# Earlier placement of the first head group's value and bonus products relative to its triangular inverse in the RWKV mixer

A Trainium2 kernel in Tile, reviewed for correctness before it was run.

## The reference

~~~python
import jax, jax.numpy as jnp
from jax import lax
import numpy as np
D_MODEL = 2048
BATCH = 1
SEQ = 256
DEPTH = 1
MIX_WIDTH = D_MODEL
POOL_WIDTH = MIX_WIDTH // 2
RWKV_WIDTH = MIX_WIDTH - POOL_WIDTH
POOL_WINDOWS = (2, 4, 8, 16)
N_POOL_GROUPS = len(POOL_WINDOWS)
POOL_GROUP = POOL_WIDTH // N_POOL_GROUPS
HEAD_SIZE = 64
N_RWKV_HEADS = RWKV_WIDTH // HEAD_SIZE
D_DECAY_LORA = 64
D_AAA_LORA = 64
D_MV_LORA = 32
D_GATE_LORA = 160
D_FF = 4 * D_MODEL
D_PLE = 256
NORM_EPS = 1e-6
GN_EPS = 64e-5
SHIFT_WIDTH = 3 * RWKV_WIDTH + D_DECAY_LORA + D_AAA_LORA + D_GATE_LORA
IN_WIDTH = POOL_WIDTH + SHIFT_WIDTH
kernel_name = "hymba_pool_rwkv7_hybrid"
def rms_norm(x, g):
    xf = x.astype(jnp.float32)
    y = xf * lax.rsqrt(jnp.mean(xf * xf, axis=-1, keepdims=True) + NORM_EPS)
    return (y * g.astype(jnp.float32)).astype(x.dtype)
def token_shift(z, mu):
    zf = z.astype(jnp.float32)
    z_prev = jnp.pad(zf, ((0, 0), (1, 0), (0, 0)))[:, :-1]
    return zf + (z_prev - zf) * mu.astype(jnp.float32)
def causal_multiscale_pool(u):
    B, T, _ = u.shape
    uf = u.astype(jnp.float32).reshape(B, T, N_POOL_GROUPS, POOL_GROUP)
    cs = jnp.cumsum(uf, axis=1)
    t = jnp.arange(T)
    outs = []
    for gi, win in enumerate(POOL_WINDOWS):
        c = cs[:, :, gi]
        lagged = jnp.pad(c, ((0, 0), (win, 0), (0, 0)))[:, :T]
        cnt = jnp.minimum(t + 1, win).astype(jnp.float32)[None, :, None]
        outs.append((c - lagged) / cnt - uf[:, :, gi])
    return jnp.stack(outs, axis=2)
def wkv7_scan(r, decay, k, v, a_vec, b_vec):
    B, T, H, N = r.shape
    xs = tuple(jnp.swapaxes(z, 0, 1) for z in (r, decay, k, v, a_vec, b_vec))
    def step(S, inp):
        r_t, w_t, k_t, v_t, a_t, b_t = inp
        sa = jnp.einsum('bhij,bhj->bhi', S, a_t)
        S = S * w_t[:, :, None, :] + sa[..., None] * b_t[:, :, None, :] + v_t[..., None] * k_t[:, :, None, :]
        y = jnp.einsum('bhij,bhj->bhi', S, r_t)
        return S, y
    S0 = jnp.zeros((B, H, N, N), jnp.float32)
    _, y = lax.scan(step, S0, xs)
    return jnp.swapaxes(y, 0, 1)
def rwkv7_time_mix(zr, zk, zv, zw, za, zg, zvr, v_first, w0, w_up, a0, a_up, g_up,
                   v0, v_up, k_k, k_a, r_k, gn_g, gn_b):
    f32 = jnp.float32
    B, T, _ = zr.shape
    H, N = N_RWKV_HEADS, HEAD_SIZE
    r = zr
    k = zk
    v = zv
    w = -jax.nn.softplus(-(w0.astype(f32) + jnp.tanh(zw) @ w_up.astype(f32))) - 0.5
    decay = jnp.exp(-jnp.exp(w))
    a = jax.nn.sigmoid(a0.astype(f32) + za @ a_up.astype(f32))
    g = jax.nn.sigmoid(zg) @ g_up.astype(f32)
    if zvr is None:
        v_first = v
    else:
        v = v + (v_first - v) * jax.nn.sigmoid(v0.astype(f32) + zvr @ v_up.astype(f32))
    hs = lambda z: z.reshape(B, T, H, N)
    kk = hs(k * k_k.astype(f32))
    kk = kk / jnp.maximum(jnp.linalg.norm(kk, axis=-1, keepdims=True), 1e-12)
    k = k * (1.0 + (a - 1.0) * k_a.astype(f32))
    r_h, k_h, v_h, a_h = hs(r), hs(k), hs(v), hs(a)
    y = wkv7_scan(r_h, hs(decay), k_h, v_h, -kk, kk * a_h)
    mu = jnp.mean(y, axis=-1, keepdims=True)
    var = jnp.mean(jnp.square(y - mu), axis=-1, keepdims=True)
    y = (y - mu) * lax.rsqrt(var + GN_EPS) * gn_g.astype(f32).reshape(H, N) + gn_b.astype(f32).reshape(H, N)
    y = y + jnp.sum(r_h * k_h * r_k.astype(f32), axis=-1, keepdims=True) * v_h
    return y.reshape(B, T, RWKV_WIDTH) * g, v_first
def setup_inputs(seed: int = 0) -> dict:
    key = jax.random.key(seed)
    ks = iter(jax.random.split(key, 40))
    f32 = jnp.float32
    def nrm(shape, scale):
        return jax.random.normal(next(ks), shape, f32) * scale
    def unif(shape, lo, hi):
        return jax.random.uniform(next(ks), shape, f32, minval=lo, maxval=hi)
    L, Lm1, D, R = DEPTH, DEPTH - 1, D_MODEL, RWKV_WIDTH
    return {
        "x": nrm((BATCH, SEQ, D), 1.0),
        "p": nrm((DEPTH, BATCH, SEQ, D_PLE), 1.0),
        "attn_norm": 1.0 + nrm((L, D), 0.02),
        "w_in": nrm((L, D, IN_WIDTH), D ** -0.5),
        "mu_shift": unif((L, SHIFT_WIDTH), 0.0, 1.0),
        "w_vres_dn": nrm((Lm1, D, D_MV_LORA), D ** -0.5),
        "mu_vres": unif((Lm1, D_MV_LORA), 0.0, 1.0),
        "v0": nrm((Lm1, R), 0.5),
        "v_up": nrm((Lm1, D_MV_LORA, R), D_MV_LORA ** -0.5),
        "pool_w": nrm((L, N_POOL_GROUPS, POOL_GROUP, POOL_GROUP), POOL_GROUP ** -0.5),
        "pool_scale": 0.5 + nrm((L, POOL_WIDTH), 0.1),
        "w0": unif((L, R), -4.0, 1.0),
        "w_up": nrm((L, D_DECAY_LORA, R), D_DECAY_LORA ** -0.5),
        "a0": nrm((L, R), 0.3),
        "a_up": nrm((L, D_AAA_LORA, R), D_AAA_LORA ** -0.5),
        "g_up": nrm((L, D_GATE_LORA, R), D_GATE_LORA ** -0.5),
        "k_k": 0.85 + nrm((L, R), 0.05),
        "k_a": 1.0 + nrm((L, R), 0.05),
        "r_k": nrm((L, N_RWKV_HEADS, HEAD_SIZE), 0.1),
        "gn_g": 1.0 + nrm((L, R), 0.02),
        "gn_b": nrm((L, R), 0.02),
        "w_out": nrm((L, MIX_WIDTH, D), MIX_WIDTH ** -0.5),
        "mlp_norm": 1.0 + nrm((L, D), 0.02),
        "w_ffn_up": nrm((L, D, D_FF), D ** -0.5),
        "w_ffn_down": nrm((L, D_FF, D), D_FF ** -0.5),
        "ple_norm": 1.0 + nrm((L, D), 0.02),
        "w_ple_gate": nrm((L, D, D), D ** -0.5),
        "w_ple_proj": nrm((L, D_PLE, D), D_PLE ** -0.5),
        "final_norm": 1.0 + nrm((D,), 0.02),
    }
def reference(x, p, attn_norm, w_in, mu_shift, w_vres_dn, mu_vres, v0, v_up, pool_w, pool_scale,
              w0, w_up, a0, a_up, g_up, k_k, k_a, r_k, gn_g, gn_b, w_out, mlp_norm, w_ffn_up,
              w_ffn_down, ple_norm, w_ple_gate, w_ple_proj, final_norm):
    B, T, _ = x.shape
    R = RWKV_WIDTH
    o_w = 3 * R
    o_a = o_w + D_DECAY_LORA
    o_g = o_a + D_AAA_LORA
    v_first = None
    for i in range(DEPTH):
        h = rms_norm(x, attn_norm[i])
        if i == 0:
            z = h @ w_in[0]
        else:
            z = h @ jnp.concatenate([w_in[i], w_vres_dn[i - 1]], axis=1)
        z_pool = z[..., :POOL_WIDTH]
        zs = token_shift(z[..., POOL_WIDTH:IN_WIDTH], mu_shift[i])
        zvr = None if i == 0 else token_shift(z[..., IN_WIDTH:], mu_vres[i - 1])
        d = causal_multiscale_pool(z_pool)
        pool_out = jnp.einsum('btgc,gcd->btgd', d, pool_w[i].astype(jnp.float32)).reshape(B, T, POOL_WIDTH)
        pool_out = pool_out * pool_scale[i].astype(jnp.float32)
        rwkv_out, v_first = rwkv7_time_mix(
            zs[..., :R], zs[..., R:2 * R], zs[..., 2 * R:o_w], zs[..., o_w:o_a], zs[..., o_a:o_g], zs[..., o_g:],
            zvr, v_first, w0[i], w_up[i], a0[i], a_up[i], g_up[i],
            None if i == 0 else v0[i - 1], None if i == 0 else v_up[i - 1],
            k_k[i], k_a[i], r_k[i], gn_g[i], gn_b[i])
        mix = jnp.concatenate([pool_out, rwkv_out], axis=-1).astype(x.dtype)
        x = x + mix @ w_out[i]
        h2 = rms_norm(x, mlp_norm[i])
        x = x + jnp.square(jax.nn.relu(h2 @ w_ffn_up[i])) @ w_ffn_down[i]
        gate = jax.nn.sigmoid(rms_norm(x, ple_norm[i]) @ w_ple_gate[i])
        x = x + gate * (p[i] @ w_ple_proj[i])
    return rms_norm(x, final_norm)
_drawn_inputs = setup_inputs
def setup_inputs(seed=0):
    import zlib
    import numpy as np
    out = dict(_drawn_inputs(seed))
    spreads = {}
    factors = {'attn_norm': 3.654,
     'k_k': 47.686,
     'k_a': 2.773,
     'gn_g': 155.484,
     'gn_b': 165.842,
     'mlp_norm': 10.407,
     'ple_norm': 200.0,
     'final_norm': 20.332,
     'p': 8.0,
     'pool_scale': 6.216,
     'w_ple_gate': 8.0,
     'w_ple_proj': 8.0}
    for name, (base, spread) in spreads.items():
        noise = np.random.default_rng([zlib.crc32(name.encode()), seed]).standard_normal(out[name].shape)
        drawn = base * np.exp(spread * noise) if base else spread * noise
        out[name] = __import__('jax').numpy.asarray(drawn.astype(out[name].dtype))
    for name, factor in factors.items():
        out[name] = (out[name] * factor).astype(out[name].dtype)
    return out
~~~

## The kernel before

This version passed the check below.

Parts that the change does not touch are left out, as marked.

~~~python
import math
from contextlib import ExitStack
import concourse.bass as bass
import concourse.tile as tile
from concourse import mybir
from concourse._compat import with_exitstack
from concourse.masks import make_identity, make_upper_triangular
F32 = mybir.dt.float32
F32R = mybir.dt.float32r
AF = mybir.ActivationFunctionType
ALU = mybir.AluOpType
AX = mybir.AxisListType
PSUM = bass.MemoryType.PSUM
T = 256
D = 2048
NK = D // 128
FF = 8192
NORM_EPS = 1e-6
GN_EPS = 64e-5
WDEC = math.exp(-0.5)
WINDOWS = (2, 4, 8, 16)
NSPLIT = 2
PARAM_COLS = {}
# ... lines 24 to 32 left out
NPAR = _o
# ... lines 34 to 53 left out
):
    nc = tc.nc
    const = ctx.enter_context(tc.tile_pool(name="const", bufs=1))
    wp = ctx.enter_context(tc.tile_pool(name="wp", bufs=3))
    act = ctx.enter_context(tc.tile_pool(name="act", bufs=1))
    psm = ctx.enter_context(tc.tile_pool(name="psm", bufs=4, space=PSUM))
    rctx = ctx.enter_context(ExitStack())
    mixc = rctx.enter_context(tc.tile_pool(name="mixc", bufs=1))
    psr = rctx.enter_context(tc.tile_pool(name="psr", bufs=4, space=PSUM))
    def mm_bank(name):
        return psm.tile([128, 512], F32, tag="mm", name=name)
    def rw_bank(name):
        return psr.tile([128, 512], F32, tag="rw", name=name)
# ... lines 67 to 70 left out
    par_sb = const.tile([128, NPAR], F32, name="par_sb")
# ... lines 72 to 75 left out
    eps_n = const.tile([128, 1], F32, name="eps_n")
    nc.vector.memset(eps_n, NORM_EPS)
    warm = const.tile([128, 1], F32, name="warm")
    nc.scalar.activation(warm, eps_n, AF.Sqrt)
    eps_g = const.tile([128, 1], F32, name="eps_g")
    nc.vector.memset(eps_g, GN_EPS)
    ident = const.tile([128, 128], F32, name="ident")
    make_identity(nc, ident)
    ones = mixc.tile([128, 128], F32, name="ones")
    nc.vector.memset(ones, 1.0)
    jsum = mixc.tile([128, 128], F32, name="jsum")
    cmask = mixc.tile([128, 128], F32, name="cmask")
    rmask = mixc.tile([128, T], F32, name="rmask")
    sbd = [mixc.tile([128, 4, 128], F32, name=f"sbd{i}") for i in range(2)]
# ... lines 90 to 93 left out
    cen = mixc.tile([128, 128], F32, name="cen")
    jhead = mixc.tile([128, 32], F32, name="jhead")
# ... lines 96 to 104 left out
    edge = mixc.tile([128, 4, 16], F32, name="edge")
# ... lines 106 to 109 left out
    wband = mixc.tile([128, 4, 272], F32, name="wband")
# ... lines 111 to 120 left out
    omu = mixc.tile([128, m1 - m0], F32, name="omu")
    oka = mixc.tile([128, 8], F32, name="oka")
# ... lines 123 to 128 left out
    def load_raw(src, n, name):
# ... lines 130 to 133 left out
        if own:
            raw = fp.tile([128, 1024], F32, tag="raw2", bufs=3, name=f"raw_{name}")
        else:
            raw = wp.tile([128, 1024], F32, tag="raw", name=f"raw_{name}")
        nc.sync.dma_start(raw[:, 0:n], src)
        return raw
    def split_w(raw, name, after=None):
        wh = wp.tile([128, 1024], F32R, tag="wh", name=f"wh_{name}")
        wl = wp.tile([128, 1024], F32R, tag="wl", name=f"wl_{name}")
        with tc.high_priority(20000):
            for a in range(2):
                with tc.issue_after(after.ins) if after is not None else ExitStack():
                    nc.scalar.activation(wh[:, a * 512 : (a + 1) * 512], raw[:, a * 512 : (a + 1) * 512], AF.Copy)
            low = behind.get(f"{name} low")
            with tc.issue_after(low.ins) if low is not None else ExitStack():
                nc.vector.tensor_tensor(wl, raw, wh.bitcast(F32), op=ALU.subtract)
# ... lines 150 to 167 left out
    def gemm_cols(src, acts, name, consume, hooks=()):
# ... lines 169 to 190 left out
        consume(banks)
    behind = {}
    def gemm_toks(src, acts, name, consume, kps=None, hooks=()):
        banks = [mm_bank(f"{name}_b{i}") for i in range(2)]
        kps = list(range(src.shape[0])) if kps is None else kps
        hooks = dict(hooks)
        for i, kp in enumerate(kps):
            if kp in hooks:
                hooks[kp]()
            raw = load_raw(src[kp].rearrange("p a n -> p (a n)"), 1024, f"{name}_{kp}")
            halves = split_w(raw, f"{name}_{kp}", behind.get(f"{name}_{kp}"))
            for part in range(2):
                for a in range(2):
# ... lines 204 to 206 left out
                    for tt in range(2):
                        ts_ = slice(tt * 128, (tt + 1) * 128)
                        if part:
                            last = i == len(kps) - 1 and a == 1
# ... lines 211 to 249 left out
    def a8(slot, name, dt=F32):
        return act.tile([128, 2048], dt, tag=f"a{slot}", name=name)
    def rms_stat(srcs, name):
        s4 = const.tile([128, 2, 2], F32, tag="s4", bufs=2, name=f"s4_{name}")
        for tt in range(2):
            for hf in range(2):
                junk = fp.tile([128, 1024], F32, tag="junk", bufs=1, name=f"junk_{name}{tt}{hf}")
                nc.scalar.activation(
                    junk, srcs[tt][:, hf * 1024 : (hf + 1) * 1024], AF.Square, accum_out=s4[:, tt, hf : hf + 1]
                )
        ss = const.tile([128, 2], F32, tag="ss", bufs=2, name=f"ss_{name}")
        nc.vector.tensor_tensor(ss, s4[:, :, 0], s4[:, :, 1], op=ALU.add)
        return ss
    def rms_inv(ss, name):
        rs = const.tile([128, 2], F32, tag="rs", bufs=2, name=f"rs_{name}")
# ... lines 265 to 272 left out
    rp = rctx.enter_context(tc.tile_pool(name="rp", bufs=1))
    def e4(tag):
        return rp.tile([128, 4, T], F32, tag=tag, name=f"{tag}_t")
    hsel_f = rp.tile([128, 4, 128], F32, tag="BKt", name="hsel_f")
# ... lines 277 to 279 left out
    hsel = mixc.tile([128, 4, 128], F32R, name="hsel")
# ... lines 281 to 283 left out
    def shift_evac(dst, src, mu_ap, omu_ap):
        nc.scalar.activation(dst, src, AF.Copy, scale=omu_ap)
        return nc.vector.scalar_tensor_tensor(
            dst[:, 1:T], src[:, 0 : T - 1], mu_ap, dst[:, 1:T], op0=ALU.mult, op1=ALU.add
        )
    wag_banks = [mm_bank(f"wag_b{i}") for i in range(2)]
    xq = [rp.tile([128, 2, 4, T], F32, tag="AR", bufs=2, name=f"xq{i}") for i in range(2)]
# ... lines 291 to 296 left out
    def squares(q):
        sq = rp.tile([128, 4, T], F32, tag=f"q{q}", name=f"sqx{q}")
# ... lines 299 to 305 left out
    def load_wag(tag, k0, n):
        wr = rp.tile([128, n, 288], F32, tag=tag, name=f"wag{k0}")
# ... lines 308 to 310 left out
    def wag_prod(k0, n):
        th, tl = halves_tags[0]
        halves_tags.reverse()
        wh, wl = (rp.tile([128, n, 288], F32R, tag=tg, name=f"wag{hl}{k0}") for tg, hl in ((th, "h"), (tl, "l")))
# ... lines 315 to 318 left out
        for k in range(k0, k0 + n):
            h, l = hT(k)
            nc.vector.scalar_tensor_tensor(l, xt(k), col("attn_norm", k), h.bitcast(F32), op0=ALU.mult, op1=ALU.subtract)
        nc.vector.tensor_tensor(wl, wr, wh.bitcast(F32), op=ALU.subtract)
        for part in range(2):
# ... lines 324 to 381 left out
    rs1 = const.tile([128, 2], F32, tag="rs", bufs=2, name="rs_n1")
# ... lines 383 to 385 left out
    zf = mixc.tile([128, 3, T], F32, name="zf")
    zwa, zg, zg2 = zf[:, 0], zf[:, 1], zf[0:64, 2]
    def wag_out():
        wagS = rp.tile([128, 576], F32, tag="SC", bufs=2, name="wagS")
# ... lines 390 to 406 left out
    def z_product(i, tag, mu_name, gi, stage="a0"):
        box = []
        def consume(banks):
            if stage == "a0":
                zt = a8(0, f"{tag}{gi}s")[:, 0:1024].rearrange("p (a n) -> p a n", a=2)
            else:
                zt = rp.tile([128, 2, 512], F32, tag=stage, name=f"{tag}{gi}s")
# ... lines 414 to 417 left out
        def turn():
# ... lines 419 to 429 left out
            if (tag, gi) == ("zr", 1):
                behind["zp0_2 low"] = moved
            return dst
        gen = queued(gemm_toks(w_in[i + gi], hT, f"{tag}{gi}", consume))
# ... lines 434 to 438 left out
    def pair_tile(tag, name, **kw):
        t_ = rp.tile([128, 2, 512], F32R, tag=tag, name=name, **kw)
        return t_[:, 0, :], t_[:, 1, :]
    def block_sum(src, name, consume):
        s = flat(src)
        for hf in range(2):
            b = rw_bank("bsum")
            nc.tensor.matmul(b, jsum, s[:, hf * 512 : (hf + 1) * 512], start=True, stop=True)
            consume(hf, b)
    def prod3(o, lh, ll, rh, rl, first=True, last=True):
        nc.tensor.matmul(o, lh, rh, start=first, stop=False, skip_group_check=True)
# ... lines 450 to 456 left out
    def rwkv_lora(gi):
        raw = rp.tile([128, 512], F32, tag="tF", name=f"wa{gi}")
# ... lines 459 to 461 left out
        def products(half):
            pair = rw_bank("lw"), rw_bank("la")
            for j in range(2):
                p = half * 2 + j
                for bk, r in zip(pair, (slice(0, 64), slice(64, 128))):
                    nc.tensor.matmul(
                        bk[:, j * T : (j + 1) * T], raw[r, p * 128 : (p + 1) * 128], zwa[r],
# ... lines 469 to 486 left out
        for p in range(4):
            nc.vector.tensor_tensor_scan(cs[:, p, :], rmask, sg[:, p, :], 0.0, op0=ALU.mult, op1=ALU.add)
        P = e4("tA")
        nc.scalar.activation(P, cs, AF.Exp, scale=-WDEC)
        pc = rp.tile([128, 4, 4], F32, tag="pc", bufs=2, name=f"pc{gi}")
# ... lines 492 to 494 left out
    def rwkv_k(gi, st, zk):
# ... lines 496 to 500 left out
        EI = e4("tC")
# ... lines 502 to 517 left out
        for half in range(2):
# ... lines 519 to 524 left out
            for j in range(2):
                p = half * 2 + j
                with tc.high_priority(30000):
                    nc.vector.scalar_tensor_tensor(
                        kkn[:, p, :], zk[:, p, :], col("k_k", 4 * gi + p), b[:, j * T : (j + 1) * T], op0=ALU.mult, op1=ALU.mult
                )
        for p in range(4):
            nc.scalar.activation(
                k2[:, p, :], aa[:, p, :], AF.Identity, scale=col("k_a", 4 * gi + p), bias=oka[:, 4 * gi + p : 4 * gi + p + 1]
            )
        nc.vector.tensor_tensor(k2, k2, zk, op=ALU.mult)
        AR = rp.tile([128, 4, 4, 2, 64], F32, tag="AR", bufs=2, name=f"AR{gi}")
        BK = rp.tile([128, 4, 4, 2, 64], F32, tag="BK", name=f"BK{gi}")
# ... lines 538 to 541 left out
        bb = e4("tF")
        nc.vector.tensor_tensor(bb, kkn, aa, op=ALU.mult)
        nc.vector.tensor_tensor(slot(BK, 0), v3(bb), v3(EI), op=ALU.mult)
        nc.vector.tensor_tensor(slot(BK, 1), v3(k2), v3(EI), op=ALU.mult)
        nc.vector.scalar_tensor_tensor(
            slot(AR, 0)[:, :, 1:64], v3(kkn)[:, :, 1:64], -1.0, v3(P)[:, :, 0:63], op0=ALU.mult, op1=ALU.mult
        )
        nc.vector.tensor_scalar_mul(slot(AR, 0)[:, :, 0:1], v3(kkn)[:, :, 0:1], -1.0)
        st.update(k2=k2, AR=AR, BK=BK)
    def rwkv_r(gi, st, zr):
        P, AR, k2 = st["P"], st["AR"], st["k2"]
        nc.vector.tensor_tensor(
            AR.rearrange("p a c i t -> p (a c) i t")[:, :, 1, :],
            zr.rearrange("p a (c t) -> p (a c) t", t=64),
            P.rearrange("p a (c t) -> p (a c) t", t=64),
            op=ALU.mult,
        )
        rk = yb(gi, 0)
        for p in range(4):
            nc.vector.scalar_tensor_tensor(
                rk[:, p, :], zr[:, p, :], col("r_k", 4 * gi + p), k2[:, p, :], op0=ALU.mult, op1=ALU.mult
            )
        st["rk"] = rk
    def rwkv_scores(gi, st, cs=(0, 1, 2, 3)):
        AR, BK = st["AR"], st["BK"]
        if 0 in cs:
            st["SC"] = rp.tile([128, 2, 4, 8, 64], F32, tag="SC", bufs=2, name=f"SC{gi}")
        SC = st["SC"]
        cm = cmask.rearrange("s (k t) -> s k t", k=2)
        for c in cs:
# ... lines 572 to 582 left out
            for e in range(2):
                nc.vector.tensor_tensor(
                    SC[:, :, c].rearrange("s k (p e) t -> s k p e t", e=2)[:, :, :, e, :],
                    bks[e].rearrange("s (p k t) -> s k p t", k=2, t=64),
                    cm.unsqueeze(2).to_broadcast([128, 2, 4, 64]), op=ALU.mult,
                )
    def rwkv_sources(gi, st):
# ... lines 590 to 595 left out
        BKt = rp.tile([128, 3, 4, 128], F32, tag="BKt", name=f"BKt{gi}")
# ... lines 597 to 599 left out
                nc.tensor.transpose(b[:, p * 128 : (p + 1) * 128], BK[:, p, c].rearrange("p i t -> p (i t)"), ident)
            nc.scalar.activation(BKt[:, c].rearrange("s p j -> s (p j)"), b, AF.Copy)
        st["BKt"] = BKt
    def inverse(gi, st):
        SC = st["SC"]
        SCu = SC[:, 0].rearrange("s c h t -> s (c h) t")
        tags = ("tB", "tD", "tE") if gi else ("q0", "q1", "q2")
        AT, X, tmp = (
            rp.tile([128, 32, 32], F32, tag=tg, name=f"{nm}{gi}") for nm, tg in zip(("AT", "X", "tmp"), tags)
        )
        for q in range(2):
            r = slice(q * 32, q * 32 + 32)
            nc.scalar.activation(tmp[r], SCu[r, :, q * 32 : q * 32 + 32], AF.Copy)
        nc.scalar.activation(tmp[64:128], tmp[0:64], AF.Copy)
        W = X[:, 0:16]
        nc.gpsimd.memset(W, 0.0)
        for i in range(2):
            r = slice(i * 64, i * 64 + 64)
            nc.gpsimd.memset(W[r].rearrange("u j t -> u (j t)")[:, i::34], 1.0)
        yield
        nc.vector.transpose(AT.rearrange("u s t -> u t s"), tmp.rearrange("s u t -> s t u"))
        yield
        while gi and "u" not in behind:
            yield
        with tc.issue_after(behind["u"].ins) if gi else ExitStack():
            nc.scalar.activation(tmp[64:96], SCu[0:32, :, 32:64], AF.Copy)
        st["A12"] = tmp[64:96]
        for k in range(31):
            n, m = k // 2 + 1, 31 - k
            t_ = X.rearrange("u j t -> u (j t)")[:, 512 : 512 + n * m].rearrange("u (j t) -> u j t", t=m)
            held = {(1, 11): "state1", (1, 16): "state2"}.get((gi, k))
            while held and held not in behind:
                yield
            with tc.issue_after(behind[held].ins) if held else ExitStack():
                nc.vector.tensor_tensor(
                    t_, W[:, 0:n, k : k + 1].to_broadcast([128, n, m]),
                    AT[:, k, k + 1 : 32].unsqueeze(1).to_broadcast([128, n, m]), op=ALU.mult,
                )
            nc.vector.tensor_tensor(W[:, 0:n, k + 1 : 32], W[:, 0:n, k + 1 : 32], t_, op=ALU.add)
            yield
        T1G = rp.tile([96, 32, 32], F32, tag=tags[0], name=f"T1G{gi}")
        for i in range(2):
            nc.vector.transpose(T1G[64:96].rearrange("t u j -> t j u")[:, i::2], W[i * 64 : i * 64 + 32])
            yield
        for i in range(2):
            nc.vector.tensor_copy(tmp[0:64, i::2, :], W[i * 64 : i * 64 + 64])
            yield
        for hf in range(2):
            h = slice(hf * 16, hf * 16 + 16)
            nc.vector.transpose(X[0:64].rearrange("j u t -> j t u")[:, h], tmp[0:64].rearrange("u j t -> u t j")[:, h])
            yield
        for q in range(2):
            r = slice(q * 32, q * 32 + 32)
            nc.scalar.activation(SCu[r, :, q * 32 : q * 32 + 32], X[r], AF.Copy)
        st["T1G"] = T1G
        yield
    def rwkv_merge(gi, st):
        SC, T1G = st["SC"], st["T1G"]
        SCu = SC[:, 0].rearrange("s c h t -> s (c h) t")
        A12 = st["A12"]
        def block_products(name, left, right, place):
            b = rw_bank(name)
            for q in range(16):
                u = slice(2 * q, 2 * q + 2)
                nc.tensor.matmul(
                    b[q % 2 * 64 : q % 2 * 64 + 64, q // 2 * 64 : q // 2 * 64 + 64], left(u), right(u),
                    start=q < 2, stop=True, skip_group_check=True,
                )
            for r in range(4):
                src = b[r * 32 : r * 32 + 32].rearrange("t (m j) -> t m j", j=64)[:, :, r % 2 * 32 : r % 2 * 32 + 32]
                with tc.high_priority(30000):
                    nc.scalar.activation(place[:, r::4], src, AF.Copy)
        def two(t_):
            return t_.rearrange("u b j -> u (b j)")
        block_products("gm", lambda u: two(A12[:, u]), lambda u: two(T1G[64:96, u]), T1G[32:64])
        fill(4.19 if gi else 1.52)
        block_products("qm", lambda u: two(T1G[32:64, u]), lambda u: SCu[32:64, u, 32:64], SCu[0:32, :, 32:64])
    def rwkv_values(gi, st, zv):
        uvs = [rp.tile([128, 2, 8, 64], F32, tag=f"q{i}", name=f"UV{gi}_{i}") for i in range(2)]
        UV = [uvs[c // 2][:, c % 2] for c in range(4)]
        for tt in range(2):
            b = rw_bank("vt")
            for p in range(4):
                nc.tensor.matmul(b[:, p * 128 : (p + 1) * 128], zv[:, p, tt * 128 : (tt + 1) * 128], cen, start=True, stop=True)
            for i in range(2):
                with tc.high_priority(30000):
                    nc.scalar.activation(flat3(UV[2 * tt + i])[64:128], b[i * 64 : (i + 1) * 64, :], AF.Copy)
        bon = st["rk"]
        bf, vf = flat(bon), flat(zv)
        block_sum(
            st["rk"], f"rk{gi}",
            lambda hf, b: nc.vector.tensor_tensor(
                bf[:, hf * 512 : (hf + 1) * 512], b, vf[:, hf * 512 : (hf + 1) * 512], op=ALU.mult
            ),
        )
        st["UV"] = UV
    def rwkv_core(gi, st, started=None):
        AR, pc, SC, BKt, UV = st["AR"], st["pc"], st["SC"], st["BKt"], st["UV"]
        YT = yb(gi, 1)
        Rs = rp.tile([64, 2, 8, 64], F32, tag="q2", name=f"R{gi}")
        yss = rp.tile([128, 2, 8, 64], F32, tag="q3", name=f"ys{gi}")
        ARs = e4("tE" if gi else "tA").rearrange("j a t -> j (a t)")[:, 0:768]
        ARs = ARs.rearrange("j (q c i t) -> j q c i t", q=2, c=3, i=2)
        for i in range(2):
            nc.gpsimd.tensor_copy(ARs[:, :, :, 1 - i], AR[:, 1::2, 1:4, i])
        heads = (0, 2, 1, 3, 4, 6, 5, 7)
        def half(h, y):
            r = 64 if (h // 2 % 2 == 1) != y else 0
            return slice(r, r + 64)
        def two_halves(dst, b, y):
            d = flat3(dst).rearrange("s (q r x) -> s q r x", q=2, r=2)
            v = b.rearrange("s (q r x) -> s q r x", q=2, r=2)
            for r in range(2):
                copied = nc.scalar.activation(d[:, :, r], v[half(2 * r, y), :, r], AF.Copy)
            return copied
        def direct(b, c, h):
            nc.tensor.matmul(
                b[half(h, False), h * 64 : h * 64 + 64], SC[64:128, 0, c, h, :], UV[c][64:128, h, :],
                start=h in (0, 2), stop=c == 0, skip_group_check=True,
            )
        b = rw_bank("rym")
        for h in heads:
            direct(b, 0, h)
        for c in range(4):
            cur, nxt = sbd[c % 2], sbd[(c + 1) % 2]
# ... lines 725 to 731 left out
            R = Rs[:, c % 2]
            with tc.high_priority(30000):
                copied = two_halves(R, b, False)
            if (gi, c) == (0, 0):
                behind["zv1_2"] = copied
            if 0 < c < 3:
                for e in range(2):
                    r = slice(e * 64, e * 64 + 64)
                    with tc.high_priority(30000):
                        nc.vector.tensor_tensor(
                            nxt[r, :, r], cur[r, :, r], pc[r, :, c : c + 1].to_broadcast([64, 4, 64]), op=ALU.mult
                        )
            fill(1.59 if gi else 1.14)
# ... lines 745 to 754 left out
            if (gi, c) == (0, 0):
                behind["zv1_3"] = behind["u"] = copied
            if c == 0 and started is not None:
                with tc.issue_after(copied.ins):
                    started()
            fill(0.72 if gi else 0.86)
            if c < 3:
# ... lines 762 to 768 left out
                for e in range(2):
                    r = slice(e * 64, e * 64 + 64)
                    with tc.high_priority(30000):
                        if c == 0:
# ... lines 773 to 775 left out
                if gi == 0 and c:
                    behind[f"state{c}"] = added
            for h in heads:
                nc.tensor.matmul(
# ... lines 780 to 788 left out
            if c < 3:
                fill(1.07 if gi else 1.61)
        return YT, st["rk"], yss
    def rwkv_norm1(gi, YT, bon, yss):
        norm1 = group_norm(gi, 1, yss[:, 1])
# ... lines 794 to 798 left out
    def group_norm(gi, tt, ysb):
        with tc.high_priority(25000):
            vs = rp.tile([128, 8], F32, tag="gv", bufs=2, name=f"gv{gi}{tt}")
            sq = rp.tile([128, 8, 64], F32, tag="sq", name=f"sqy{gi}{tt}")
# ... lines 803 to 805 left out
            nc.vector.reciprocal(vs, vs)
            nc.vector.tensor_tensor(ysb, ysb, vs.unsqueeze(2).to_broadcast([128, 8, 64]), op=ALU.mult)
        return ysb
    def group_out(gi, tt, ysb, YT):
# ... lines 810 to 817 left out
    def rwkv_out(gi, YT, bon, mg):
        raw = rp.tile([128, 768], F32, tag="gu", name=f"gu{gi}")
# ... lines 820 to 828 left out
        for j in range(2):
            for half in range(2):
                r = slice(half * 32, half * 32 + 32)
                nc.tensor.matmul(
                    banks[half][:, j * T : (j + 1) * T], raw[r, 512 + j * 128 : 640 + j * 128], zg2[r],
                    start=False, stop=True, skip_group_check=True,
                )
        for half in range(2):
            hs = slice(half * 512, (half + 1) * 512)
            nc.vector.tensor_tensor(yf[:, hs], yf[:, hs], flat(bon)[:, hs], op=ALU.add)
            nc.vector.tensor_tensor(yf[:, hs], yf[:, hs], banks[half], op=ALU.mult)
            split_sb(mg[:, hs], mg[:, 1024 + half * 512 : 1536 + half * 512], yf[:, hs])
    def pool_in(i, banks):
        zt = rp.tile([128, 2, 512], F32, tag="zr" if i else "zk", name=f"zt{i}")
# ... lines 843 to 846 left out
    def pool_chunk(i, zt):
        ds_ = []
        for wi in range(2):
# ... lines 850 to 852 left out
            for ct in range(2):
                c = slice(wi * 256 + ct * 128, wi * 256 + ct * 128 + 128)
                nc.tensor.matmul(
                    bank[:, ct * T : ct * T + 144], zt[:, 0, c], wband[:, g, 0:144],
# ... lines 857 to 866 left out
    def pool_weights(i):
        praw = load_raw(pool_w[i].rearrange("p w k n -> p (w k n)"), 1024, f"pw{i}")
        t_ = rp.tile([128, 2, 2, 512], F32R, tag="AR", bufs=2, name=f"pws{i}")
# ... lines 870 to 872 left out
    def pool_mix(i, ds_, pws):
        mp = a8(1 + i, f"mp{i}", F32R)
        with tc.high_priority(30000):
            for wi in range(2):
# ... lines 877 to 882 left out
                for ct in range(2):
# ... lines 884 to 887 left out
                    nc.vector.scalar_tensor_tensor(
                        mp[:, 1024 + j * T : 1024 + (j + 1) * T], src, col("pool_scale", 2 * g + ct), h_ap.bitcast(F32),
                        op0=ALU.mult, op1=ALU.subtract,
                    )
        return mp
    z_zk0 = z_product(4, "zk", "mu_k", 0)
    z_zr0 = z_product(2, "zr", "mu_r", 0)
    z_zv0 = z_product(6, "zv", "mu_v", 0)
    z_zk1 = z_product(4, "zk", "mu_k", 1)
    z_zr1 = z_product(2, "zr", "mu_r", 1)
    pool = []
    p_zp0 = queued(gemm_toks(w_in[0], hT, "zp0", pool.append))
    z_zv1 = z_product(6, "zv", "mu_v", 1, "zr")
    p_zp1 = queued(gemm_toks(w_in[1], hT, "zp1", lambda banks: pool.append(pool_in(1, banks))))
    head()
    head_norm()
    fill(0.00)
    wag_out()
    early.close()
    zk0 = z_zk0(1.33)
    fill(2.45)
    st0 = rwkv_lora(0)
    rwkv_k(0, st0, zk0)
    rwkv_r(0, st0, z_zr0())
    fill(9.54)
    rwkv_scores(0, st0)
    beside += [inverse(0, st0), 1.69, 0.0]
    rwkv_sources(0, st0)
    zv0 = z_zv0()
    fill(0.25)
    st1 = rwkv_lora(1)
    rwkv_k(1, st1, z_zk1(1.33))
    rwkv_r(1, st1, z_zr1())
    run(beside.pop(0) if beside else ())
    beside.clear()
    rwkv_values(0, st0, zv0)
    make_bands()
    fill(8.39)
    rwkv_scores(1, st1)
    fill(0.00)
    rwkv_merge(0, st0)
    beside += [inverse(1, st1), 0.50, 0.0]
    fill(3.06)
    def first_pool():
        pool[0] = pool_in(0, pool[0])
    core0 = rwkv_core(0, st0, first_pool)
    mg0 = a8(0, "mg0", F32R)
    rwkv_out(0, *rwkv_norm1(0, *core0), mg0)
    rwkv_sources(1, st1)
    finish(p_zp0)
    ds0 = pool_chunk(0, pool[0])
    pws0 = pool_weights(0)
    zv1 = z_zv1()
    fill(2.66)
    mixes = [pool_mix(0, ds0, pws0), None]
    run(beside.pop(0) if beside else ())
    beside.clear()
    rwkv_merge(1, st1)
    rwkv_values(1, st1, zv1)
    xr = [a8(3 + tt, f"x{tt}") for tt in range(2)]
    for tt in range(2):
        nc.sync.dma_start(xr[tt], x[tt * 128 : (tt + 1) * 128, :])
    def mix(k):
        m, j = mixes[k // 4], k % 4
        return m[:, j * T : (j + 1) * T], m[:, 1024 + j * T : 1024 + (j + 1) * T]
    def residual(banks, n):
# ... lines 954 to 958 left out
    o_a = [
        queued(gemm_toks(w_out[n], mix, f"o{n}a", lambda banks, n=n: residual(banks, n), (4, 5, 0, 1))) for n in range(4)
    ]
    fill(0.92)
# ... lines 963 to 976 left out
    fp = ctx.enter_context(tc.tile_pool(name="fp", bufs=1))
    psw = ctx.enter_context(tc.tile_pool(name="psw", bufs=2, space=PSUM))
    def wide_bank(name):
        return psw.tile([128, 2, 512], F32, tag="wide", name=name)
    def gemm_wide(src, acts, name, consume, first=None):
        for half in range(2):
            bank = wide_bank(f"{name}_w{half}")
            for kq in range(4):
# ... lines 985 to 987 left out
                for a, (wh, wl) in enumerate(split_w(raw, f"{name}{half}_{kq}")):
                    for b in range(2):
                        k = kq * 4 + 2 * a + b
                        hl = acts(k)
                        cs = [slice(b * 256 + ct * 128, b * 256 + ct * 128 + 128) for ct in range(2)]
                        for ct in range(2):
                            nc.tensor.matmul(
# ... lines 995 to 1002 left out
    def transposed(name):
        hl = fp.tile([128, 2, NK, T], F32R, tag="h2", name=name)
        h, l = hl[:, 0], hl[:, 1]
        def part(norm, n, pair=None):
            for j2 in range(2 * n, 2 * n + 2):
# ... lines 1008 to 1018 left out
                for jj in range(2):
# ... lines 1020 to 1022 left out
                    nc.vector.scalar_tensor_tensor(
                        l[:, j, :], src, col(norm, j), h[:, j, :].bitcast(F32), op0=ALU.mult, op1=ALU.subtract
                    )
        return part, lambda k: hl[:, :, k, :]
    h2_part, h2 = transposed("h2")
    deep.append("w_out")
    for n in range(4):
        run(gemm_toks(w_out[n], mix, f"o{n}", lambda banks: residual(banks, n), (6, 7, 2, 3)))
        if n < 3:
            h2_part("mlp_norm", n)
    def h2_rest():
        h2_part("mlp_norm", 3, [mm_bank(f"h2t{i}") for i in range(2)])
    s2 = const.tile([128, 2], F32, name="s2sq")
    def inv_ms():
        ss2 = rms_stat(xr, "n2")
        nc.vector.tensor_scalar(s2, ss2, 1.0 / D, NORM_EPS, op0=ALU.mult, op1=ALU.add)
        nc.vector.reciprocal(s2, s2)
        nc.vector.tensor_scalar_mul(ns2, s2, -1.0)
    h3_box = []
    kept = []
    def keep():
        kp = len(kept)
        raw = fp.tile([128, 1024], F32, tag="graw", bufs=2, name=f"graw{kp}")
        nc.sync.dma_start(raw, w_gate[3, kp].rearrange("p a n -> p (a n)"))
        w = fp.tile([128, 2048], F32R, tag="y", bufs=8, name=f"gk{kp}")
# ... lines 1048 to 1052 left out
    SEVEN = (1, 3, 4, 6, 8, 9, 11, 13)
    s_slots = (0, 2, 5, 1)
    ns2 = const.tile([128, 2], F32, name="ns2")
    def activation_sums(box, kp, r):
# ... lines 1057 to 1060 left out
        t_ = fp.tile([128, 1024], F32, tag="junk", bufs=1, name=f"s{kp}")
# ... lines 1062 to 1070 left out
    visits_of = {}
    for hf in range(2):
        for pair in range(2):
            last = hf + pair == 2
            squares_of[hf, pair] = (1, 3, 6, 9, 11) if last else SEVEN
            visits_of[hf, pair] = (0, 2, 1, 4, 3, *range(5, 16)) if last else (range(16), (0, 2, 1, 5, 3, 4, 7, 6, 10, 8, 9, 12, 11, 14, 13, 15))[pair]
    in_line = [(*hp, kp) for hp, visits in visits_of.items() for kp in visits if kp in squares_of[hp]]
    begun = []
# ... lines 1079 to 1081 left out
    def begin_sum(after=None):
        n = len(begun)
        if not ring:
            ring.append(fp.tile([128, 1024], F32, tag="S", name="ring"))
        if n < len(in_line):
            hf, pair, kp = in_line[n]
            if after is not None:
                nc.gpsimd.tensor_copy(slot(n)[:, 0:1], after[:, 0:1])
            nc.gpsimd.dma_start(slot(n), w_down[pair, hf * 16 + kp, 1, :, 1, :])
            nc.gpsimd.dma_start(slot(n), w_down[pair, hf * 16 + kp, 0, :, 1, :], accum_op=ALU.add)
            begun.append(n)
    def summed(*square):
        return slot(in_line.index(square))
    def down_sweep(hf, pair, ys, sboxes, hooks=(), between=None):
        nm = f"d{hf}{pair}"
        seven, visits = squares_of[hf, pair], visits_of[hf, pair]
        hooks = dict(hooks)
        b2, b4, b3, bx = (mm_bank(f"{nm}_b{i}") for i in range(4))
# ... lines 1100 to 1118 left out
        def half_tiles(name):
            turns.append(name)
            if len(turns) % 4 == 1:
                return [fp.tile([128, 1024], F32R, tag=f"{hl}4", name=f"{hl}_{name}") for hl in ("wh", "wl")]
            return [wp.tile([128, 1024], F32R, tag=hl, name=f"{hl}_{name}") for hl in ("wh", "wl")]
        def halves_of(src, name, own=False):
            wh, wl = [fp.tile([128, 1024], F32R, tag="graw", bufs=2, name=f"{hl}_{name}") for hl in ("wh", "wl")] if own and hf + pair < 2 else half_tiles(name)
# ... lines 1126 to 1133 left out
        def add(tt, c, src, scale=s2):
            nc.vector.scalar_tensor_tensor(xs(tt, c), src, scale[:, tt : tt + 1], xs(tt, c), op0=ALU.mult, op1=ALU.add)
        def panel(kp, c, name, rows):
            return load_raw(w_down[pair, hf * 16 + kp, c, :, 0:rows].rearrange("p r n -> p (r n)"), rows * 512, name)
        for q, kp in enumerate(visits):
            if q in hooks:
# ... lines 1140 to 1143 left out
            if kp in seven:
                i = SEVEN.index(kp)
                st = sboxes[kp][:, i % 2 * 1024 : i % 2 * 1024 + 1024]
                s1, s2_, s3, s4 = ((st[:, c * 128 : c * 128 + 128], st[:, 512 + c * 128 : 640 + c * 128]) for c in range(4))
                p1 = summed(hf, pair, kp)
                t2 = p1
                wa = fp.tile([128, 1024], F32R, tag="junk", bufs=1, name=f"wa{nm}_{kp}")
# ... lines 1151 to 1172 left out
            if kp == max(seven):
                u = fp.tile([128, 512], F32, tag="r", bufs=2, name=f"u{nm}")
# ... lines 1175 to 1189 left out
    def ffn_half(hf):
        sboxes = {}
        ys = []
        for i in range(8):
            f = hf * 8 + i
            y = fp.tile([128, 2048], F32R, tag="y", bufs=8, name=f"y{f}")
            def square(bi, bank):
                r = fp.tile([128, 512], F32, tag="r", bufs=2, name=f"r{f}_{bi}")
                r2 = r.rearrange("p (c t) -> p c t", c=2)
                nc.scalar.activation(r2, bank[:, :, T : 2 * T], AF.Copy)
                nc.vector.tensor_tensor(r2, bank[:, :, 0:T], r2, op=ALU.add)
                nc.vector.scalar_tensor_tensor(r, r, 0.0, r, op0=ALU.max, op1=ALU.mult)
                split_sb(y[:, bi * 512 : bi * 512 + 512], y[:, 1024 + bi * 512 : 1024 + bi * 512 + 512], r)
                if f in (4, 5) and bi:
# ... lines 1204 to 1208 left out
            if f == 1:
                inv_ms()
        if hf == 1:
            h3_part, h3 = transposed("h3")
            h3_box.append(h3)
        down_sweep(hf, 0, ys, sboxes)
        if hf == 0:
            down_sweep(hf, 1, ys, sboxes)
        else:
            down_sweep(hf, 1, ys, sboxes, {5: keep, 8: keep, 11: keep, 14: keep}, lambda: [h3_part("ple_norm", n) for n in range(2)])
            for n in range(2, 4):
                h3_part("ple_norm", n)
# ... lines 1221 to 1224 left out
    phl = fp.tile([128, 1024], F32R, tag="S", name="phl")
# ... lines 1226 to 1228 left out
    for n in range(4):
        def copy_out(banks):
            for tt in range(2):
                nc.scalar.activation(pp[tt][:, n * 512 : (n + 1) * 512], banks[tt], AF.Copy)
        run(gemm_toks(w_proj[n], lambda k: (ph[:, k * T : (k + 1) * T], pl[:, k * T : (k + 1) * T]), f"pp{n}", copy_out))
    fn = a8(0, "fn")
    nc.sync.dma_start(fn, fnorm.partition_broadcast(128))
    rs3 = rms_inv(rms_stat(xr, "n3"), "n3")
    ss4 = const.tile([128, 2, 5], F32, name="ss4")
    part = const.tile([128, 1], F32, name="part")
    def gated(tt, n0, n, slot, src, last=False):
        ns = slice(n0, n0 + n)
        g_ = fp.tile([128, 512], F32, tag="r", bufs=2, name=f"gate{n0}{tt}")
        gt, pr = g_[:, 0:n], g_[:, 512 - n : 512]
        nc.scalar.activation(gt, src, AF.Sigmoid, scale=rs3[:, tt : tt + 1])
        if last:
            nc.scalar.activation(warm, gt[:, 0:1], AF.Sqrt)
        nc.vector.tensor_tensor(pr, gt, pp[tt][:, ns], op=ALU.mult)
        nc.vector.tensor_tensor(xr[tt][:, ns], xr[tt][:, ns], pr, op=ALU.add)
        if last:
            nc.vector.tensor_tensor_reduce(
                pr, xr[tt][:, ns], xr[tt][:, ns], 1.0, part, op0=ALU.mult, op1=ALU.add, accum_out=ss4[:, tt, slot : slot + 1]
            )
        else:
            nc.scalar.activation(pr, xr[tt][:, ns], AF.Square, accum_out=ss4[:, tt, slot : slot + 1])
        nc.vector.tensor_tensor(xr[tt][:, ns], xr[tt][:, ns], fn[:, ns], op=ALU.mult)
    def gated_both(n):
        return lambda banks: [gated(tt, n * 512, 512, n, banks[tt]) for tt in range(2)]
    for n in range(3):
        run(gemm_toks(w_gate[n], h3, f"gt{n}", gated_both(n), None, {kp: keep for kp in ((1, 4) if n < 2 else ())}))
    def kept_product(tt, c0, n, name):
        bank = mm_bank(name)
        o, ts_ = bank[:, 0:n], slice(tt * 128, (tt + 1) * 128)
        for k in range(NK):
            hl = h3(k)
# ... lines 1264 to 1269 left out
    def final(tt, total):
        sc = const.tile([128, 1], F32, name=f"rsf{tt}")
# ... lines 1272 to 1282 left out
    ssf = const.tile([128, 1], F32, name="ssf")
# ... lines 1284 to 1289 left out
def _layout(i):
    import numpy as np
    def cols(v):
        return np.reshape(v, (-1, 128)).T
    def panels(w):
# ... lines 1295 to 1308 left out
    par = np.concatenate(
        [
            cols(a["attn_norm"][0]), cols(a["mlp_norm"][0]), cols(a["ple_norm"][0]),
            cols(mu[0:1024]), cols(mu[1024:2048]), cols(mu[2048:3072]), mu_wag,
            cols(a["w0"][0]), cols(a["a0"][0]), cols(a["k_k"][0]), cols(a["k_a"][0]), cols(a["r_k"][0].reshape(-1)),
            cols(a["gn_g"][0]), cols(a["gn_b"][0]), cols(a["pool_scale"][0]),
        ],
        axis=1,
# ... lines 1317 to 1334 left out
def kernel(**inputs):
# ... lines 1336 to 1342 left out
    for name, v in _layout(inputs).items():
        v = _np.ascontiguousarray(v)
        arrays[f"in_{name}_dram"] = v
        args.append(nc.dram_tensor(f"in_{name}_dram", v.shape, _mybir.dt.from_np(v.dtype), kind="ExternalInput").ap())
    args.append(nc.dram_tensor("out_0_dram", (T, D), _mybir.dt.float32, kind="ExternalOutput").ap())
# ... lines 1348 to 1352 left out
~~~

## The change

The change moves `rwkv_values(0, st0, zv0)` ahead of the point where the first group's triangular inverse is drained, so that its value transposes and bonus products overlap the end of that inverse. The last bonus multiply is recorded as `behind["bonus"]`. Step 29 of the inverse for group 0 is queued behind it on the Vector engine, so the bonus multiply runs before the closing Vector work of the inverse and releases its PSUM banks sooner.

~~~diff
--- before.py
+++ after.py
@@ -626,9 +626,9 @@
         st["A12"] = tmp[64:96]
         for k in range(31):
             n, m = k // 2 + 1, 31 - k
             t_ = X.rearrange("u j t -> u (j t)")[:, 512 : 512 + n * m].rearrange("u (j t) -> u j t", t=m)
-            held = {(1, 11): "state1", (1, 16): "state2"}.get((gi, k))
+            held = {(0, 29): "bonus", (1, 11): "state1", (1, 16): "state2"}.get((gi, k))
             while held and held not in behind:
                 yield
             with tc.issue_after(behind[held].ins) if held else ExitStack():
                 nc.vector.tensor_tensor(
@@ -685,14 +685,12 @@
                 with tc.high_priority(30000):
                     nc.scalar.activation(flat3(UV[2 * tt + i])[64:128], b[i * 64 : (i + 1) * 64, :], AF.Copy)
         bon = st["rk"]
         bf, vf = flat(bon), flat(zv)
-        block_sum(
-            st["rk"], f"rk{gi}",
-            lambda hf, b: nc.vector.tensor_tensor(
-                bf[:, hf * 512 : (hf + 1) * 512], b, vf[:, hf * 512 : (hf + 1) * 512], op=ALU.mult
-            ),
-        )
+        def weighted(hf, b):
+            cols = slice(hf * 512, (hf + 1) * 512)
+            behind["bonus"] = nc.vector.tensor_tensor(bf[:, cols], b, vf[:, cols], op=ALU.mult)
+        block_sum(st["rk"], f"rk{gi}", weighted)
         st["UV"] = UV
     def rwkv_core(gi, st, started=None):
         AR, pc, SC, BKt, UV = st["AR"], st["pc"], st["SC"], st["BKt"], st["UV"]
         YT = yb(gi, 1)
@@ -917,11 +915,11 @@
     fill(0.25)
     st1 = rwkv_lora(1)
     rwkv_k(1, st1, z_zk1(1.33))
     rwkv_r(1, st1, z_zr1())
+    rwkv_values(0, st0, zv0)
     run(beside.pop(0) if beside else ())
     beside.clear()
-    rwkv_values(0, st0, zv0)
     make_bands()
     fill(8.39)
     rwkv_scores(1, st1)
     fill(0.00)
~~~

## The check

The check is the build for the chip, then a run in the instruction-level simulator with its race detector on. The run must end, and the outputs must be finite and agree with the reference within bounds. The ways it can end:

A. it passes
B. a data race: two accesses to the same memory (SBUF, PSUM or DRAM) that nothing orders, a PSUM bank conflict among them
C. a semaphore race: a wait that different increments can meet, or an increment or clear that is not ordered with a wait and can change what the wait sees
D. deadlock or hang: instructions wait on each other for ever, whether the build finds the cycle, the simulator stops, or the run times out
E. NaN or inf turns up in an output or on the way
F. wrong values: finite, but they differ from the reference by more than the check allows
G. a read of memory that was never written or still holds another tile's data, or an access out of bounds
H. the build refuses the kernel: no space, an operand or instruction that the hardware rules do not allow, or a check of the builder such as low-precision accumulation
I. the chip stops the program with an error

## The review, before the run

**Slots of the tags q0 and q1 (highest risk).** `rp` has `bufs=1`, and neither routine overrides it for these tags.
- For `gi == 0`, `inverse` uses `("q0", "q1", "q2")` for `AT`, `X` and `tmp`. Later it takes a fourth tile, `T1G = rp.tile([96, 32, 32], F32, tag=tags[0], ...)`, which is also `q0`.
- `rwkv_values` takes `UV0_0` and `UV0_1` with `tag=f"q{i}"`, that is `q0` and `q1`. Each of these tiles fills the single 4 KiB slot of its tag.

Order of first writes to `q0` before the change: `AT`, `T1G`, `UV0_0`. `run(beside.pop(0))` finished the inverse before `rwkv_values` was traced. `UV0_0` then waited for `T1G`'s last readers in `rwkv_merge(0)`. Those readers need nothing from `UV`, so the chain ended.

Order after the change: the generator cannot pass `k == 29` until `"bonus"` is in `behind`, and only `rwkv_values` puts it there. `T1G` comes after `k == 30`, so it is always traced after the UV copies `flat3(UV[2 * tt + i])[64:128]`. The order for `q0` is now `AT`, `UV0_0`, `T1G`.

Following the waits:
- `UV0_0` needs `AT` released. Its last reads are at k = 29 and 30, after the bonus. The bonus uses only `rk`, `jsum`, `zv` and a PSUM bank, so this step resolves.
- `T1G`'s first write, the transpose into `T1G[64:96]`, needs `UV0_0` released, which means after its last reader.
- `UV0_0` holds `UV[0]` and `UV[1]`, which `rwkv_core(0)` reads, for example in `direct`. Chunk 1 depends on the solve of chunk 0, which uses the inverted blocks in `SC`.
- Those blocks are completed by `rwkv_merge(0)`, whose first product reads `T1G[64:96, u]`.

So `T1G` waits for `UV0_0`, which waits for the core, which waits for the merge, which waits for `T1G`. One slot cannot break the cycle. Reordering ready work does not help, because tiles of one tag are first written in code order. `UV0_1` in `q1` adds to the jam: it waits for `X`, whose last read is the `SCu` copy that closes the inverse. The core's solve lines are partly left out, but they are the only consumer for which the inverse is built.

**PSUM banks.** `psr` has four banks. `vt` takes two and `bsum` two. The `vt` banks stay held until the UV copies run, while the `bsum` banks are freed by the bonus multiplies. Taken alone, four fit in four. The second `vt` bank stays held as part of the same cycle.

**The new hold in `inverse`.** `while held and held not in behind: yield` cannot spin for ever at trace time, because `rwkv_values(0)` now precedes the draining `run`. `issue_after` adds an edge on the Vector engine, and both instructions are there. The bonus does not depend on steps 29 or 30, so the edge itself makes no cycle.

**The `weighted` closure.** The slices, operands and multiply match the old lambda. Recording the instruction changes nothing in the data. Group 1 overwrites `behind["bonus"]` later, but only `(0, 29)` reads it, so this is safe.

**Races, numerics, uninitialised reads.** No arithmetic, shape or dtype changes. Tile generates the semaphores from accesses. `zv0`, `rk`, `cen` and `jsum` all exist before the new call position. Nothing new is read before it is written.

**Least trusted place:** the `q0` slot shared by `AT`, `UV0_0` and `T1G`. The build should find no instruction that can be scheduled and report a deadlock over slots.

Chances: A 3%, B 0.5%, C 0.5%, D 93%, E 0.3%, F 0.7%, G 0.5%, H 1.3%, I 0.2%.

Forecast: D

## The result

The version deadlocked.

~~~text
DeadlockException: Deadlock detected!
Tile x0_2724 (needed by I-2726, InstDMACopy from kernel.py::947) is waiting for a slot of tag 'a3' of pool 'act' (bufs=1); all of that tag's slots are held by hTh1_157.
Tile x1_2725 (needed by I-2727, InstDMACopy from kernel.py::947) is waiting for a slot of tag 'a4' of pool 'act' (bufs=1); all of that tag's slots are held by hTl0_158.
Tile gu1_3181 (needed by I-3182, InstDMACopy from kernel.py::818) is waiting for a slot of tag 'gu' of pool 'rp' (bufs=1); all of that tag's slots are held by gu0_2399.
Tile UV0_1_1629 (needed by I-1642, InstActivation from kernel.py::686) is waiting for a slot of tag 'q1' of pool 'rp' (bufs=1); all of that tag's slots are held by X0_1131.
Tile T1G0_1668 (needed by I-1669, InstStreamTranspose from kernel.py::642) is waiting for a slot of tag 'q0' of pool 'rp' (bufs=1); all of that tag's slots are held by UV0_0_1628.
Tile wl_zv1_1_2005 (needed by I-2008, InstTensorTensor from kernel.py::149) is waiting for a slot of tag 'wl' of pool 'wp' (bufs=3); all of that tag's slots are held by wl_zp0_6_1840, wl_zp0_7_1892, wl_zv1_0_1944.
Tile raw_zv1_4_2192 (needed by I-2193, InstDMACopy from kernel.py::138) is waiting for a slot of tag 'raw' of pool 'wp' (bufs=3); all of that tag's slots are held by raw_zv1_1_2002, raw_zv1_2_2059, raw_zv1_3_2135.
Tile tE_t_2736 (needed by I-2737, InstTensorCopy from kernel.py::702) is waiting for a slot of tag 'tE' of pool 'rp' (bufs=1); all of that tag's slots are held by tmp1_1927.
If the tiles on a line above must be live at the same time, raise bufs= for their tag or give some of them another tag.
  line 1346, in kernel: with _tile.TileContext(nc) as tc:
~~~

## The repair

A later version passed the same check. Against the failing version:

~~~diff
--- before.py
+++ after.py
@@ -668,34 +668,38 @@
             for r in range(4):
                 src = b[r * 32 : r * 32 + 32].rearrange("t (m j) -> t m j", j=64)[:, :, r % 2 * 32 : r % 2 * 32 + 32]
                 with tc.high_priority(30000):
                     nc.scalar.activation(place[:, r::4], src, AF.Copy)
         def two(t_):
             return t_.rearrange("u b j -> u (b j)")
         block_products("gm", lambda u: two(A12[:, u]), lambda u: two(T1G[64:96, u]), T1G[32:64])
         fill(4.19 if gi else 1.52)
         block_products("qm", lambda u: two(T1G[32:64, u]), lambda u: SCu[32:64, u, 32:64], SCu[0:32, :, 32:64])
-    def rwkv_values(gi, st, zv):
+    def rwkv_values(gi, st, zv, ahead=lambda: None):
         uvs = [rp.tile([128, 2, 8, 64], F32, tag=f"q{i}", name=f"UV{gi}_{i}") for i in range(2)]
         UV = [uvs[c // 2][:, c % 2] for c in range(4)]
+        turned = []
         for tt in range(2):
             b = rw_bank("vt")
             for p in range(4):
                 nc.tensor.matmul(b[:, p * 128 : (p + 1) * 128], zv[:, p, tt * 128 : (tt + 1) * 128], cen, start=True, stop=True)
-            for i in range(2):
-                with tc.high_priority(30000):
-                    nc.scalar.activation(flat3(UV[2 * tt + i])[64:128], b[i * 64 : (i + 1) * 64, :], AF.Copy)
+            turned.append(b)
         bon = st["rk"]
         bf, vf = flat(bon), flat(zv)
         def weighted(hf, b):
             cols = slice(hf * 512, (hf + 1) * 512)
             behind["bonus"] = nc.vector.tensor_tensor(bf[:, cols], b, vf[:, cols], op=ALU.mult)
         block_sum(st["rk"], f"rk{gi}", weighted)
+        ahead()
+        for tt, b in enumerate(turned):
+            for i in range(2):
+                with tc.high_priority(30000):
+                    nc.scalar.activation(flat3(UV[2 * tt + i])[64:128], b[i * 64 : (i + 1) * 64, :], AF.Copy)
         st["UV"] = UV
     def rwkv_core(gi, st, started=None):
         AR, pc, SC, BKt, UV = st["AR"], st["pc"], st["SC"], st["BKt"], st["UV"]
         YT = yb(gi, 1)
         Rs = rp.tile([64, 2, 8, 64], F32, tag="q2", name=f"R{gi}")
         yss = rp.tile([128, 2, 8, 64], F32, tag="q3", name=f"ys{gi}")
         ARs = e4("tE" if gi else "tA").rearrange("j a t -> j (a t)")[:, 0:768]
         ARs = ARs.rearrange("j (q c i t) -> j q c i t", q=2, c=3, i=2)
         for i in range(2):
@@ -910,20 +914,19 @@
     fill(9.54)
     rwkv_scores(0, st0)
     beside += [inverse(0, st0), 1.69, 0.0]
     rwkv_sources(0, st0)
     zv0 = z_zv0()
     fill(0.25)
     st1 = rwkv_lora(1)
     rwkv_k(1, st1, z_zk1(1.33))
     rwkv_r(1, st1, z_zr1())
-    rwkv_values(0, st0, zv0)
-    run(beside.pop(0) if beside else ())
+    rwkv_values(0, st0, zv0, lambda: run(beside.pop(0) if beside else ()))
     beside.clear()
     make_bands()
     fill(8.39)
     rwkv_scores(1, st1)
     fill(0.00)
     rwkv_merge(0, st0)
     beside += [inverse(1, st1), 0.50, 0.0]
     fill(3.06)
     def first_pool():
~~~

## Which parts matter

Each of these was run through the same check:

- only the part of the repair at lines 677 to 680 (from `def rwkv_values(gi, st, zv):`) of the failing version: deadlocked, as before
- the repair without its part at lines 684 to 686 (from `for i in range(2):`) of the failing version: deadlocked, as before
- the repair without its part at lines 919 to 920 (from `rwkv_values(0, st0, zv0)`) of the failing version: deadlocked, as before

## Why

**Cause.** The pool `rp` has `bufs=1`, and neither routine overrides it for the tags `q0` and `q1`, so each of these tags has one slot. For group 0, `inverse` uses `("q0", "q1", "q2")` for `AT`, `X` and `tmp`. It later takes `T1G = rp.tile([96, 32, 32], F32, tag=tags[0], ...)`, which is `q0` again. `rwkv_values` puts its two `UV` tiles on `tag=f"q{i}"`, which is `q0` and `q1`.

Before the change, `run(beside.pop(0) ...)` finished the inverse ahead of `rwkv_values(0, st0, zv0)`. The first writes to `q0` therefore came in the order `AT`, `T1G`, `UV0_0`. The change swaps the two calls. It also holds step `k == 29` until `behind["bonus"]` exists, and only `rwkv_values` sets that key. `T1G` is created after the loop over `k`, so its first write now always follows the copies into `UV`. The order on `q0` becomes `AT`, `UV0_0`, `T1G`.

**How the message comes about.**
1. `UV0_0` gets `q0` once `AT`, last read at `k == 30`, is released. The message names `UV0_0_1628` as holder, so this step succeeded.
2. `T1G0_1668`, later in code order, needs `q0` for the transpose at line 642. It waits until every accessor of the earlier `UV0_0` is done.
3. Those accessors include work in `rwkv_core(0)`, which follows `rwkv_merge(0)`. The merge reads `T1G[64:96, u]` and finishes the inverse in `SC`. The core needs the finished inverse for its solve, so the cycle closes.

The `q1` line of the message belongs to the same knot. `UV0_1_1629` waits for `X0_1131`. `W` is `X[:, 0:16]`, and the transposes into `T1G[64:96]` read it. The later transposes into `X[0:64]` overwrite what the first of those reads. `X` therefore cannot reach its last read, the copy back into `SCu`, before `T1G` has a slot.

The lines for `gu1`, `x0`, `x1`, `raw`, `wl` and `tE` concern later work. They fit a backlog behind the stalled group, and all of them cleared with the repair. The code for some of those links is left out.

**Repair.** Three pieces act together.
- Lines 684 to 686 take the copies into `UV` out of the first loop and keep the banks in `turned`.
- The added block calls `ahead()` after the bonus and makes the copies only then.
- Lines 919 to 920 pass the drain of the inverse in as `ahead`.

The first writes to `q0` are again `AT`, `T1G`, `UV0_0`, while the bonus is still traced before step 29. The `UV` `tile()` calls stay at the top of the function, ahead of `T1G`'s creation. First writes decide, so this does no harm.

The runs of parts agree.
- Without 684 to 686 the copies still precede the drain, and the build deadlocks.
- Without 919 to 920 the default `ahead` does nothing, the drain follows the copies, and the build deadlocks.
- Lines 677 to 680 alone add only a parameter and an empty list, and the build deadlocks.

This is a cure and not a silencing. The cyclic wait is gone, because `T1G`'s readers in the merge need nothing from `UV`. `weighted` and the entry `(0, 29): "bonus"` stay as they were. They make the drain depend on `rwkv_values`, but they are not themselves in the cycle.

**Not settled.** Part of the core's solve is left out, so the exact accessor that pins `UV0_0` is not printed. Separate tags for `T1G` and `UV` would also break the cycle if the space exists; not run. Restoring only the old call order while keeping the `(0, 29)` hold would make the inverse wait for a key not yet set; not run.

## On a chip

No program reaches a chip, because the exception is raised while the kernel is being built, at `with _tile.TileContext(nc) as tc:`. The cyclic wait is in the slot assignment itself and is not an artefact of simulation. This rests on the tool message and the code; no chip run is shown.

## The review in hindsight

The review forecast D and named the slot wait that the tool reports, `T1G` on `UV0_0`, with the cycle that the code puts around it: `T1G` waits for `UV0_0`, which waits for the core, which waits for the merge, which waits for `T1G`. The deciding step was listing the first writes to `q0` before and after the change, with `tag=tags[0]` for `T1G` and `tag=f"q{i}"` for `UV` side by side. It also saw that the `k == 29` hold fixes `T1G` behind the `UV` copies.

It went on to close the tempting wrong suspect. The `issue_after` edge makes no cycle of its own, and the message bears this out, because `UV0_0` did get `AT`'s slot.

One step was left short. It said `UV0_1` "waits for `X`, whose last read is the `SCu` copy that closes the inverse" without saying why that copy is stuck. The link is in the printed code: `W = X[:, 0:16]` is read into `T1G[64:96]`, and `X[0:64]` is overwritten afterwards. This did not affect the forecast.

## What to carry to other kernels

When a call is moved across a generator or helper that allocates tiles, list the first writes of every shared tag in the old and the new order, including tiles the helper takes late. With `bufs=1`, a tile first written between two tiles of one computation on the same tag deadlocks if one of its readers needs a result that depends on the later of the two. Moving the `tile()` call does not matter; the place of the first write does, as the repair shows. To bring part of a routine forward, look first for a part that does not write the shared tag, and check what that part keeps held meanwhile: in the repair the two `vt` banks, of the four in `psr`, stay taken until the copies.
